# A change to a kernel

A Trainium2 kernel in Tile for eight cores. Each change is traced through the code before it is run; then its result is given, and at the end why.

## The inputs

From the reference program:

~~~python
D_MODEL = 1024
BATCH = 1
SEQ = 256
DEPTH = 4
CTX_LEN = 256
GRID_W = 64
N_MIXERS = 3
EPS = 1e-6
NA_HEADS = 16
NA_HEAD_DIM = D_MODEL // NA_HEADS
NA_KH = 8
NA_KW = 16
NA_SCALE = NA_HEAD_DIM ** -0.5
RET_HEADS = 4
RET_QK_DIM = D_MODEL // RET_HEADS
RET_V_DIM = 2 * D_MODEL // RET_HEADS
RET_CHUNK = 128
ROPE_BASE = 10000.0
CONV_WIDTH = 31
FFN_HIDDEN = 2816
FFN_CONV_WIDTH = 3
N_NA_LAYERS = (DEPTH + 2) // 3
N_RET_LAYERS = (DEPTH + 1) // 3
N_CONV_LAYERS = DEPTH // 3
kernel_name = 'hybrid_na_retnet_conformer_dit'
F32 = jnp.float32
~~~

The reference program's inputs, by name, type and shape, before any split over the cores:

~~~text
x: bfloat16 [1, 256, 1024]
c: bfloat16 [1, 1024]
ctx: bfloat16 [1, 256, 1024]
c_ctx: bfloat16 [1024]
ada_w: bfloat16 [4, 1024, 6144]
ada_b: bfloat16 [4, 6144]
norm_mix: bfloat16 [4, 1024]
norm_ffn: bfloat16 [4, 1024]
na_w_qkv: bfloat16 [2, 1024, 3072]
na_w_o: bfloat16 [2, 1024, 1024]
na_q_gain: bfloat16 [2, 64]
na_k_gain: bfloat16 [2, 64]
na_rpb: bfloat16 [2, 16, 15, 31]
ret_w_q: bfloat16 [1, 1024, 1024]
ret_w_k: bfloat16 [1, 1024, 1024]
ret_w_v: bfloat16 [1, 1024, 2048]
ret_w_g: bfloat16 [1, 1024, 2048]
ret_w_o: bfloat16 [1, 2048, 1024]
ret_gn_gain: bfloat16 [1, 2048]
ret_decay_logit: bfloat16 [1, 2, 4]
cv_w_pw1: bfloat16 [1, 1024, 2048]
cv_b_pw1: bfloat16 [1, 2048]
cv_w_dw: bfloat16 [1, 31, 1024]
cv_b_dw: bfloat16 [1, 1024]
cv_ln_g: bfloat16 [1, 1024]
cv_ln_b: bfloat16 [1, 1024]
cv_w_pw2: bfloat16 [1, 1024, 1024]
cv_b_pw2: bfloat16 [1, 1024]
ffn_w_up: bfloat16 [4, 1024, 5632]
ffn_w_dw: bfloat16 [4, 3, 2816]
ffn_b_dw: bfloat16 [4, 2816]
ffn_w_down: bfloat16 [4, 2816, 1024]
~~~

## The kernel

This version passes the check below. Parts that the changes do not touch are left out, as marked.

~~~python
import numpy as np
import concourse.bass as bass
from concourse import mybir
BF = mybir.dt.bfloat16
FH = mybir.dt.float16
F32 = mybir.dt.float32
ACT = mybir.ActivationFunctionType
OP = mybir.AluOpType
AX = mybir.AxisListType
ALL = ("core_a", "core_b", "hbm")
PAIR = ("core_a", "core_b")
GROUPS = [list(range(8))]
EPS = 1e-6
HID = 352
MT = [(0, 128), (128, 128), (256, 96)]
def input_shard_spec():
    return {
        "x": (None, None, ALL), "c": (None, ALL), "ctx": (None, None, ALL), "c_ctx": (ALL,),
        "ada_w": (None, ALL, None),
        "norm_mix": (None, ALL), "norm_ffn": (None, ALL),
        "na_w_o": (None, None, ALL), "na_rpb": (None, ALL, None, None),
        "ret_w_q": (None, None, PAIR), "ret_w_k": (None, None, PAIR),
# ... lines 23 to 29 left out
    }
def MANUAL(E):
    return {E.PE, E.Pool, E.DVE, E.Activation}
def _tables():
# ... lines 34 to 56 left out
def kernel(tc, ins, outs):
    K(tc, ins, outs).run()
class K:
    def __init__(self, tc, ins, outs):
        self.tc, self.nc, self.ins, self.out = tc, tc.nc, ins, outs[0]
    def run(self):
        tc = self.tc
        with tc.sbuf_pool(name="cst", bufs=1) as self.cp, \
# ... lines 65 to 68 left out
            self.big = {s: [self.cp.tile([128, 8, 256], FH, name=f"big_{s}{b}") for b in range(2)] for s in "cx"}
            self.small = {s: [self.cp.tile([128, 8, 4], F32, name=f"small_{s}{b}") for b in range(2)] for s in "cx"}
            self.nbig = {"c": 0, "x": 0}
            self.nsmall = {"c": 0, "x": 0}
            self.adad = [self.cp.tile([128, 8, 12], F32, name=f"adad{l}") for l in range(4)]
            outsb = [t[:] for d in (self.big, self.small) for s in "cx" for t in d[s]] + [t[:] for t in self.adad]
            with tc.collective(replica_groups=GROUPS, shared_outs=outsb, sems=56) as self.cc:
                self.isem = 0
                self.body()
    def bcast(self, dst, src, **kw):
        sem = self.cc.sems[self.isem]
        self.isem += 1
        inc = self.cc.remote_dma_broadcast_einops(dst, src, remote_sem=sem, **kw)
        self.cc.wait_inc(sem, inc, acquire=[dst])
    def nextbig(self, s):
        t = self.big[s][self.nbig[s] % 2]
        self.nbig[s] += 1
        return t
    def gather(self, s, src):
        d = self.nextbig(s)
        v = d[:] if src.dtype == FH else d[:].bitcast(src.dtype)
        self.bcast(v, src, repeat="R p f -> S p R f")
        return v
    def gather_small(self, s, src, n):
        d = self.small[s][self.nsmall[s] % 2]
        self.nsmall[s] += 1
        self.bcast(d[:, :, 0:n], src, repeat="R p f -> S p R f")
        return d
    def load(self, dst, src):
        i = self.nc.sync.dma_start(out=dst, in_=src)
        if len(self.loads) >= 3:
            self.tc.add_manual_dep(i.ins, self.loads[-3].ins.name,
                                   mybir.DependencyInfo(mybir.DependencyClass.Sync, mybir.DependencyReason.DATA), reason="pace")
        self.loads.append(i)
        return i
    def body(self):
        nc, cp, ap, ins = self.nc, self.cp, self.ap, self.ins
# ... lines 106 to 113 left out
        cin = cp.tile([128, 2], BF, name="cin")
# ... lines 115 to 117 left out
        for s, n in (("c", "ctx"), ("x", "x")):
            xin[s] = cp.tile([128, 2, 128], BF, name=f"xin_{s}")
            nc.scalar.dma_start(out=xin[s][:], in_=ins[n][0, :, :].rearrange("(t p) d -> p t d", p=128))
        identf = cp.tile([128, 128], F32, name="identf")
        nc.scalar.dma_start(out=identf[:], in_=tb1[:, :])
        self.adaw = {}
        self.ada_load(0)
        NV = 69
        vin = cp.tile([NV, 128], BF, name="vin")
# ... lines 127 to 137 left out
        fin = cp.tile([16, HID], BF, name="fin")
        w.dma_start(out=fin[0:12, :], in_=ins["ffn_w_dw"][:, :, :].rearrange("l t c -> (l t) c"))
        w.dma_start(out=fin[12:16, :], in_=ins["ffn_b_dw"][:, :])
        gin = cp.tile([4, 128], BF, name="gin")
# ... lines 142 to 144 left out
        tb = cp.tile([128, 1024], F32, name="tbl")
        w.dma_start(out=tb[:, 0:256], in_=tb2[:, 0:256])
        raws = [self.bias_raw(j) for j in range(2)]
# ... lines 148 to 150 left out
        self.perc = cp.tile([128, 257], F32, name="perc")
        q.dma_start(out=self.perc[:], in_=tb3[:, :, :].rearrange("c p f -> p c f")[:, bass.ds(pid, 1), :])
        dl = cp.tile([128, 2], BF, name="dl")
        w.dma_start(out=dl[:], in_=bass.AP(tensor=self.ins["ret_decay_logit"], offset=0, ap=[[0, 128], [1, 2]]))
        self.identf = identf
        self.ident = cp.tile([128, 128], BF, name="ident")
        nc.vector.tensor_copy(out=self.ident[:], in_=identf[:])
        self.identh = cp.tile([128, 128], FH, name="identh")
        nc.vector.tensor_copy(out=self.identh[:], in_=identf[:])
        self.onecol = cp.tile([128, 1], BF, name="onecol")
        nc.vector.memset(self.onecol[:], 1.0)
        self.onecolf = cp.tile([128, 1], F32, name="onecolf")
        nc.vector.memset(self.onecolf[:], 1.0)
        self.mhalf = cp.tile([128, 4], F32, name="mhalf")
        nc.vector.memset(self.mhalf[:], -0.5)
        self.xs = {}
        for s in "cx":
            self.xs[s] = cp.tile([128, 256], F32, name=f"xs_{s}")
            p = self.pt.tile([128, 256], BF, name="ptp", tag="tp")
# ... lines 170 to 172 left out
        self.sc = cp.tile([128, 2], FH, name="sc")
        nc.scalar.activation(out=self.sc[:], in_=cin[:], func=ACT.Silu)
        self.mod, self.am = {}, {}
        rs0 = {s: self.norm_stats(s) for s in "cx"}
        p = self.pt.tile([128, 256], BF, name="ptp", tag="tp")
        nc.tensor.transpose(p[:, 0:NV], vin[:, :], self.ident[0:NV, 0:NV])
        self.vec = cp.tile([128, NV], F32, name="vec")
        nc.vector.tensor_copy(out=self.vec[:], in_=p[:, 0:NV])
        self.ada_fin(0, self.ada_mm(0))
        h = {t: self.norm_apply(t, 0, 0, rs0[t]) for t in "cx"}
        p = self.pt.tile([128, 256], BF, name="ptp", tag="tp")
        self.dw = cp.tile([128, 3, 16], F32, name="dw")
# ... lines 185 to 187 left out
        p = self.pt.tile([128, 256], BF, name="ptp", tag="tp")
        nc.tensor.transpose(p[:, 0:4], gin[:, :], self.ident[0:4, 0:4])
        g4 = cp.tile([128, 4], F32, name="g4")
        nc.vector.tensor_copy(out=g4[:], in_=p[:, 0:4])
        self.qkg = cp.tile([128, 2], F32, name="qkg")
        nc.vector.scalar_tensor_tensor(out=self.qkg[:], in0=g4[:, 0:2], scalar=0.125, in1=g4[:, 2:4], op0=OP.mult, op1=OP.mult)
        self.rev = cp.tile([128, 128], BF, name="rev")
# ... lines 195 to 198 left out
        for s in "cx":
            for m in range(3):
                t = cp.tile([128, 258], F32, name=f"upad_{s}{m}")
# ... lines 202 to 205 left out
        for s in "cx":
            t = self.cp.tile([128, 286], BF, name=f"cpad_{s}")
# ... lines 208 to 210 left out
        self.load_ffn(0)
        self.ada_load(1)
        self.load_ret()
        self.load_ffn(1)
        self.ada_load(2)
        self.load_conv()
        self.load_ffn(2)
        self.ada_load(3)
        self.load_na(1)
        self.load_ffn(3)
        self.flags = set()
        E = mybir.EngineType
        with self.tc.manual_schedule(engines=MANUAL(E)):
            self.merge({"c": self.stream("c", h["c"]), "x": self.stream("x", h["x"]), "f": self.filler(raws, dl)})
        p = self.pm.tile([128, 512], F32, name="pmm", tag="mm")
        for t in range(2):
            nc.tensor.transpose(p[:, t * 128:t * 128 + 128], self.xs["x"][:, t * 128:t * 128 + 128], identf[:])
        ob = ap.tile([128, 256], BF, name="ob")
        nc.vector.tensor_copy(out=ob[:], in_=p[:, 0:256])
        fin_ = self.gather("x", ob[:])
        for t in range(2):
            eng = nc.sync if t == 0 else nc.scalar
            eng.dma_start(out=self.out[0, t * 128:t * 128 + 128, :].rearrange("p (r c) -> p r c", r=8),
                          in_=fin_[:, :, t * 128:t * 128 + 128])
    def merge(self, gens):
        now = 0.0
        ready = {g: 0.0 for g in gens}
        ready["f"] = 0.0
        blocked = {}
        pend = dict(gens)
        while pend:
            cand = []
            for g in pend:
                need = blocked.get(g)
                if need and not need <= self.flags:
                    continue
                cand.append((max(ready[g], now) + (0.6 if g == "f" else 0.0), "cxf".index(g), g))
            if not cand:
                raise RuntimeError(f"stuck {blocked} {sorted(self.flags)}")
            g = min(cand)[2]
            now = max(now, ready[g])
            try:
                pe, wait, *need = next(pend[g])
            except StopIteration:
                del pend[g]
                continue
            blocked[g] = set(need)
            now += pe
            ready[g] = now + wait
    def stream(self, s, h):
        for l in range(4):
            if l in (0, 3):
                yield from self.na_s(s, l // 3, h)
                if l == 3 and s == "c":
                    return
            elif l == 1:
                yield from self.ret_s(s, h)
            else:
                yield from self.conv_s(s, h)
            h = yield from self.norm_s(s, l, 1)
            yield from self.ffn_s(s, l, h)
            if l < 3:
                h = yield from self.norm_s(s, l + 1, 0)
    def filler(self, raws, dl):
        for l in range(1, 4):
            yield 0.0, 0.0, f"ffn{l - 1}c"
            src = self.ada_mm(l)
            yield 2.5, 0.5
            self.ada_fin(l, src)
            self.flags.add(f"mod{l}")
            yield 0.0, 0.0
            if l == 1:
                self.build_bias(1, raws[1])
                yield 0.0, 1.0
                self.ret_masks(dl)
                self.flags.add("masks")
                yield 0.0, 1.0
                self.build_diag()
                self.flags.add("diag")
                yield 0.0, 1.0
    def ada_load(self, l):
        w = self.wp.tile([128, 6144], BF, name="adaw", tag="adaw", bufs=1)
        for i in range(4):
            self.load(w[:, i * 1536:i * 1536 + 1536], self.ins["ada_w"][l, :, i * 1536:i * 1536 + 1536])
        self.adaw[l] = w
    def ada(self, l):
        self.ada_fin(l, self.ada_mm(l))
    def ada_mm(self, l):
        nc, cp = self.nc, self.cp
        w = self.adaw[l]
        p = self.pm.tile([128, 512], F32, name="pmm", tag="mm")
        for t in range(48):
            nc.tensor.matmul(p[:, t * 2:t * 2 + 2], lhsT=w[:, t * 128:t * 128 + 128], rhs=self.sc[:], start=True, stop=True)
        src = self.ap.tile([128, 8, 6, 2], F32, name="adas", bufs=1)
        nc.vector.tensor_copy(out=src[:].rearrange("p s j v -> p j s v"),
                              in_=p[:, 0:96].rearrange("p (j s v) -> p j s v", j=6, s=8))
        return src
    def ada_fin(self, l, src):
        nc, cp = self.nc, self.cp
        d = self.adad[l]
        self.bcast(d[:], src[:].rearrange("p s j v -> p s (j v)"), rearrange="R p S f -> S p R f")
        mod = cp.tile([128, 6, 2], F32, name=f"mod{l}")
        nc.vector.tensor_reduce(out=mod[:].rearrange("p j v -> p (j v)"), in_=d[:].rearrange("p r f -> p f r"), axis=AX.X, op=OP.add)
        nc.vector.tensor_tensor(out=mod[:], in0=mod[:],
                                in1=self.vec[:, l * 6:l * 6 + 6].unsqueeze(2).to_broadcast([128, 6, 2]), op=OP.add)
        am = cp.tile([128, 2, 2], F32, name=f"am{l}")
        for i, (sc, nv) in enumerate(((1, 24 + l), (4, 28 + l))):
            nc.vector.tensor_scalar(out=am[:, i, :], in0=mod[:, sc, :], scalar1=1.0, scalar2=self.vec[:, nv:nv + 1],
                                    op0=OP.add, op1=OP.mult)
        self.mod[l], self.am[l] = mod, am
    @staticmethod
    def v(s):
        return 0 if s == "x" else 1
    def norm(self, s, l, which):
        return self.norm_apply(s, l, which, self.norm_stats(s))
    def norms(self, st, l, which):
        rs = {s: self.norm_stats(s) for s in st}
        return {s: self.norm_apply(s, l, which, rs[s]) for s in st}
    def norm_s(self, s, l, which):
        yield 0.0, 0.9
        g = self.norm_parts(s)
        next(g)
        yield 0.05, 2.6, *([f"mod{l}"] if l and not which else [])
        pb = next(g)
        h = self.norm_apply(s, l, which, pb)
        yield 0.5, 3.6
        return h
    def norm_stats(self, s):
        g = self.norm_parts(s)
        next(g)
        return next(g)
    def norm_parts(self, s):
        nc, ap = self.nc, self.ap
        xs = self.xs[s]
        sq = ap.tile([128, 256], BF, name="sq", tag=f"sq{s}", bufs=1)
        nc.scalar.activation(out=sq[:], in_=xs[:], func=ACT.Square)
        p = self.pt.tile([128, 256], F32, name="ptp", tag="tp")
        for t in range(2):
            nc.tensor.matmul(p[:, t:t + 1], lhsT=sq[:, t * 128:t * 128 + 128], rhs=self.onecol[:], start=True, stop=True)
        ss = ap.tile([128, 2], F32, name="ss", tag=f"ss{s}")
        nc.vector.tensor_copy(out=ss[:], in_=p[:, 0:2])
        d = self.gather_small(s, ss[:], 2)
        yield None
        tot = ap.tile([128, 2], F32, name="tot", tag=f"tot{s}")
        nc.vector.tensor_reduce(out=tot[:], in_=d[:, :, 0:2].rearrange("p r f -> p f r"), axis=AX.X, op=OP.add)
        nc.vector.tensor_scalar(out=tot[:], in0=tot[:], scalar1=1.0 / 1024, scalar2=EPS, op0=OP.mult, op1=OP.add)
        rs = ap.tile([128, 2], F32, name="rs", tag=f"rs{s}")
        nc.gpsimd.tensor_tensor(out=rs[:], in0=tot[:], in1=self.mhalf[:, 0:2], op=OP.pow)
        pb = self.pt.tile([128, 256], F32, name="ptp", tag="tp")
        for t in range(2):
            nc.tensor.matmul(pb[:, t * 128:t * 128 + 128], lhsT=rs[:, t:t + 1].to_broadcast([128, 128]), rhs=self.identf[:],
                             start=True, stop=True)
        yield pb
    def norm_apply(self, s, l, which, pb):
        nc, ap = self.nc, self.ap
        xs, v = self.xs[s], self.v(s)
        tmp = ap.tile([128, 256], F32, name="ntmp", tag=f"ntmp{s}", bufs=1)
        nc.vector.scalar_tensor_tensor(out=tmp[:], in0=pb[:], scalar=self.am[l][:, which, v:v + 1], in1=xs[:],
                                       op0=OP.mult, op1=OP.mult)
        hs = ap.tile([128, 256], FH, name="hs", tag=f"hs{s}")
        nc.vector.tensor_scalar(out=hs[:], in0=tmp[:], scalar1=self.mod[l][:, 3 * which, v:v + 1], scalar2=None, op0=OP.add)
        return self.gather(s, hs[:])
    def residual(self, s, l, j, p):
        v = self.v(s)
        xs = self.xs[s]
        self.nc.vector.scalar_tensor_tensor(out=xs[:], in0=p, scalar=self.mod[l][:, j, v:v + 1], in1=xs[:],
                                            op0=OP.mult, op1=OP.add)
    def load_ffn(self, l):
        ins, pid = self.ins, self.pid
        wu = self.wp.tile([128, 8, 2 * HID], BF, name="wup", tag="wup", bufs=2)
        for hf in range(2):
            for j in range(2):
                self.load(wu[:, hf * 4:hf * 4 + 4, j * HID:j * HID + HID],
                          ins["ffn_w_up"][l, hf * 512:hf * 512 + 512, :].rearrange("(k p) c -> p k c", p=128)[:, :, bass.ds(pid * HID + j * 2816, HID)])
        wd = self.wp.tile([128, 3, 1024], BF, name="wdn", tag="wdn", bufs=2)
        self.load(wd[:, 0:2, :], ins["ffn_w_down"][l, 0:256, :].rearrange("(k p) c -> p k c", p=128))
        self.load(wd[0:96, 2, :], ins["ffn_w_down"][l, 256:352, :])
        if not hasattr(self, "wffn"):
            self.wffn = {}
        self.wffn[l] = (wu, wd)
    def ffn_s(self, s, l, h):
        nc, ap = self.nc, self.ap
        wu, wd = self.wffn[l]
        prod = ap.tile([128, 3, 256], BF, name="prod", tag=f"prod{s}", bufs=1)
        for m, (o, w) in enumerate(MT):
            p = self.pm.tile([128, 512], F32, name="pmm", tag="mm")
# ... lines 397 to 402 left out
            t = ap.tile([128, 256], F32, name="ct", tag="ct", bufs=3)
# ... lines 404 to 409 left out
            g = ap.tile([128, 256], F32, name="cg", tag="cg", bufs=3)
# ... lines 411 to 414 left out
        y = ap.tile([128, 8, 256], BF, name="ysb", tag=f"ysb{s}", bufs=1)
        for c2 in range(4):
            p = self.pm.tile([128, 512], F32, name="pmm", tag="mm")
# ... lines 418 to 425 left out
        d = self.nextbig(s)[:].bitcast(BF)
        self.bcast(d, y[:], rearrange="R p S f -> S p R f")
        yield 0.65, 3.2
        p = self.pm.tile([128, 512], F32, name="pmm", tag="mm")
# ... lines 430 to 433 left out
    def evac(self, out, in_, i):
        if i % 2 == 0:
            self.nc.vector.tensor_copy(out=out, in_=in_)
        else:
            self.nc.scalar.activation(out=out, in_=in_, func=ACT.Copy)
    def load_na(self, j):
        ins, pid = self.ins, self.pid
        wq = self.wp.tile([128, 8, 384], BF, name="wqkv", tag="wqkv", bufs=1)
        for i in range(3):
            self.load(wq[:, :, i * 128:i * 128 + 128],
                      ins["na_w_qkv"][j, :, :].rearrange("(k p) c -> p k c", p=128)[:, :, bass.ds(pid * 128 + i * 1024, 128)])
        wo = self.wp.tile([128, 8, 128], BF, name="wo", tag="wo", bufs=1)
        self.load(wo[:], ins["na_w_o"][j, :, :].rearrange("(k p) c -> p k c", p=128))
        self.wna = getattr(self, 'wna', {})
        self.wna[j] = (wq, wo)
    def bias_raw(self, j):
        nc = self.nc
        raw = self.ap.tile([128, 2, 6, 64], BF, name="braw", tag="hq", bufs=2)
        r = self.ins["na_rpb"]
        for h in range(2):
            for par in range(2):
                off = (j * 2 + h) * 465 + (7 - par - 2) * 31 - 48
                self.nc.sync.dma_start(out=raw[par * 64:par * 64 + 64, h, :, :],
                                       in_=bass.AP(tensor=r, offset=off, ap=[[1, 64], [31, 6], [1, 64]]))
        return raw
    def build_bias(self, j, raw):
        nc = self.nc
        b = self.cp.tile([128, 2, 6, 64], BF, name=f"bias{j}")
        m01 = self.tbl[:, 128:192].unsqueeze(1).to_broadcast([128, 12, 64])
        mneg = self.tbl[:, 192:256].unsqueeze(1).to_broadcast([128, 12, 64])
        rv = raw[:].rearrange("p h a b -> p (h a) b")
        nc.vector.tensor_tensor(out=rv, in0=rv, in1=m01, op=OP.mult)
        nc.vector.tensor_tensor(out=b[:].rearrange("p h a b -> p (h a) b"), in0=rv, in1=mneg, op=OP.add)
        self.bias[j] = b
    def na_s(self, s, j, h):
# ... lines 469 to 472 left out
        if s == "c":
            self.nak, self.nav = {}, {}
        qT = ap.tile([128, 256], FH, name="qT", tag=f"qT{s}", bufs=1)
        kT = ap.tile([128, 256], FH, name="kT", tag=f"kT{s}", bufs=1)
        vv = ap.tile([128, 2, 128], BF, name="vv", tag=f"vv{s}", bufs=1)
        self.nak[s], self.nav[s] = kT, vv
        sq = ap.tile([128, 2, 256], F32, name="qsq", tag="qsq", bufs=1)
        ms = ap.tile([128, 2, 4], F32, name="qms", tag=f"qms{s}", bufs=1)
        rs = ap.tile([128, 2, 4], F32, name="qrs", tag=f"qrs{s}", bufs=1)
        ps = []
        for t in range(2):
            p = self.pm.tile([128, 512], F32, name="pmm", tag="mm")
            ps.append(p)
            for k in range(8):
                nc.tensor.matmul(p[:, 0:384], lhsT=h[:, k, t * 128:t * 128 + 128], rhs=wq[:, k, :], start=(k == 0), stop=(k == 7))
            nc.scalar.activation(out=sq[:, t, :], in_=p[:, 0:256], func=ACT.Square, scale=0.125)
            nc.vector.tensor_reduce(out=ms[:, t, :], in_=sq[:, t, :].rearrange("p (g d) -> p g d", g=4), axis=AX.X, op=OP.add)
            nc.vector.tensor_scalar(out=ms[:, t, :], in0=ms[:, t, :], scalar1=EPS, scalar2=None, op0=OP.add)
            nc.gpsimd.tensor_tensor(out=rs[:, t, :], in0=ms[:, t, :], in1=self.mhalf[:], op=OP.pow)
            nc.scalar.activation(out=vv[:, t, :], in_=p[:, 256:384], func=ACT.Copy)
            yield 1.3, (1.0 if t else 0.0)
        for t in range(2):
            p = ps[t]
            qk = ap.tile([128, 256], FH, name="qkn", tag="rqT", bufs=2)
# ... lines 497 to 500 left out
            pp = self.pt.tile([128, 256], FH, name="ptp", tag="tp")
# ... lines 502 to 505 left out
            if t == 1:
                self.flags.add(f"nakv{j}{s}")
            yield 0.12, (0.6 if t else 0.3), *([f"nakv{j}c"] if t else [])
        if l == 3 and s == "c":
            return
        keys = ["x", "c"] if s == "x" else ["c"]
        nk = 256 * len(keys)
        PT = [ap.tile([128, 4, 256], FH, name="PT", tag=f"PT{hd}", bufs=1) for hd in range(2)]
        Ps = {}
        for hd in range(2):
            b0 = hd * 64
            for t in range(2):
                p = self.pm.tile([128, 512], F32, name="pmm", tag="mm")
                for ki, ks in enumerate(keys):
                    has_bias = ks == "x"
                    nc.tensor.matmul(p[:, ki * 256:ki * 256 + 256], lhsT=qT[b0:b0 + 64, t * 128:t * 128 + 128],
                                     rhs=self.nak[ks][b0:b0 + 64, :], start=True, stop=not has_bias)
                    if has_bias:
                        nc.tensor.matmul(p[:, ki * 256:ki * 256 + 256], lhsT=self.rev[:], rhs=bias[:, hd, 2 - 2 * t:6 - 2 * t, :].rearrange("p a b -> p (a b)"), start=False, stop=True)
                mx = ap.tile([128, 1], F32, name="mx", tag="mx", bufs=4)
                nc.vector.tensor_reduce(out=mx[:], in_=p[:, 0:nk], axis=AX.X, op=OP.max, negate=True)
                sm = ap.tile([128, 1], F32, name="sm", tag="sm", bufs=4)
                P = ap.tile([128, nk], FH, name="P", tag=f"P{s}", bufs=4)
                nc.scalar.activation(out=P[:, 0:nk], in_=p[:, 0:nk], func=ACT.Exp, bias=mx[:], scale=1.0, accum_out=sm[:])
                Ps[hd, t] = (P, sm)
                yield 0.35 if nk == 512 else 0.12, 0.0
        for hd in range(2):
            for t in range(2):
# ... lines 534 to 537 left out
                pp = self.pt.tile([128, 512], FH, name="ptp", tag="tp")
                for kt in range(nk // 128):
                    nc.tensor.transpose(pp[:, kt * 128:kt * 128 + 128], P[:, kt * 128:kt * 128 + 128], self.identh[:])
                self.evac(PT[hd][:, 0:nk // 128, t * 128:t * 128 + 128], pp[:, 0:nk].rearrange("p (a b) -> p a b", b=128), hd + t)
                yield 0.25 if nk == 512 else 0.12, 0.0
        yield 0.0, 0.7
        po = self.pm.tile([128, 512], F32, name="pmm", tag="mm")
        for hd in range(2):
            b0 = hd * 64
            for kt in range(nk // 128):
                nc.tensor.matmul(po[b0:b0 + 64, 0:256], lhsT=self.nav[keys[kt // 2]][:, kt % 2, b0:b0 + 64], rhs=PT[hd][:, kt, :],
                                 start=(kt == 0), stop=(kt == nk // 128 - 1))
        oT = ap.tile([128, 256], BF, name="oT", tag=f"oT{s}", bufs=1)
        nc.scalar.activation(out=oT[:], in_=po[:, 0:256], func=ACT.Copy)
        od = self.gather(s, oT[:])
        yield 0.9 if nk == 512 else 0.45, 3.2
        p = self.pm.tile([128, 512], F32, name="pmm", tag="mm")
# ... lines 555 to 558 left out
    def load_ret(self):
        ins = self.ins
        self.wret = {}
        for n, c in (("k", 256), ("q", 256), ("v", 512), ("g", 512)):
            w = self.wp.tile([128, 8, c], BF, name=f"wr{n}")
            for hf in range(c // 256):
                kk = 8 // (c // 256)
                self.load(w[:, hf * kk:hf * kk + kk, :], ins[f"ret_w_{n}"][0, hf * kk * 128:(hf + 1) * kk * 128, :].rearrange("(k p) c -> p k c", p=128))
            self.wret[n] = w
        w = self.wp.tile([128, 4, 1024], BF, name="wro")
        for hf in range(2):
            self.load(w[:, hf * 2:hf * 2 + 2, :], ins["ret_w_o"][0, hf * 256:hf * 256 + 256, :].rearrange("(k p) c -> p k c", p=128))
        self.wret["o"] = w
        self.gn = self.cp.tile([128, 512], BF, name="gn")
        self.load(self.gn[:], bass.AP(tensor=ins["ret_gn_gain"], offset=0, ap=[[0, 128], [1, 512]]))
    def ret_masks(self, dl):
        nc, cp, ap = self.nc, self.cp, self.ap
        g = nc.vector
        ng = cp.tile([128, 2], F32, name="lg_n")
        ab = cp.tile([128, 2], F32, name="lg_a")
        lg = cp.tile([128, 2], F32, name="lg")
        g.tensor_scalar(out=ng[:], in0=dl[:], scalar1=-1.0, scalar2=None, op0=OP.mult)
        nc.vector.tensor_tensor(out=ab[:], in0=ng[:], in1=dl[:], op=OP.min)
        nc.scalar.activation(out=ab[:], in_=ab[:], func=ACT.Exp)
        nc.scalar.activation(out=ab[:], in_=ab[:], func=ACT.Ln, bias=self.onecolf[:])
        g.tensor_scalar(out=ng[:], in0=dl[:], scalar1=0.0, scalar2=None, op0=OP.min)
        g.tensor_tensor(out=lg[:], in0=ng[:], in1=ab[:], op=OP.subtract)
        d = ap.tile([128, 256], F32, name="rd", tag="ct", bufs=3)
        e = ap.tile([128, 256], F32, name="re", tag="ct", bufs=3)
        t1 = ap.tile([128, 256], F32, name="rt1", tag="cg", bufs=3)
        m = ap.tile([128, 256], F32, name="rm", tag="cg", bufs=3)
        M = cp.tile([128, 4, 128], F32, name="retM")
        Mc = M[:, 0:2, :].rearrange("p a b -> p (a b)")
        Ms = M[:, 2:4, :].rearrange("p a b -> p (a b)")
        off = self.perc[:, 256:257]
        g.tensor_scalar(out=d[:], in0=self.tbl[:, 256:512], scalar1=off, scalar2=None, op0=OP.add)
        g.tensor_scalar(out=e[:], in0=d[:], scalar1=0.0, scalar2=None, op0=OP.max)
        nc.scalar.activation(out=Ms, in_=e[:], func=ACT.Exp, scale=lg[:, 0:1])
        g.tensor_scalar(out=m[:], in0=d[:], scalar1=0.0, scalar2=0.0625, op0=OP.is_ge, op1=OP.mult)
        g.tensor_tensor(out=Ms, in0=Ms, in1=m[:], op=OP.mult)
        g.tensor_scalar(out=e[:], in0=d[:], scalar1=-1.0, scalar2=0.0, op0=OP.mult, op1=OP.max)
        nc.scalar.activation(out=t1[:], in_=e[:], func=ACT.Exp, scale=lg[:, 1:2])
        g.tensor_scalar(out=m[:], in0=d[:], scalar1=0.0, scalar2=0.0625, op0=OP.is_le, op1=OP.mult)
        g.tensor_tensor(out=t1[:], in0=t1[:], in1=m[:], op=OP.mult)
        g.tensor_tensor(out=Ms, in0=Ms, in1=t1[:], op=OP.add)
        g.tensor_scalar(out=e[:], in0=d[:], scalar1=256.0, scalar2=None, op0=OP.add)
        nc.scalar.activation(out=Mc, in_=e[:], func=ACT.Exp, scale=lg[:, 0:1])
        g.tensor_scalar(out=e[:], in0=d[:], scalar1=-1.0, scalar2=256.0, op0=OP.mult, op1=OP.add)
        nc.scalar.activation(out=t1[:], in_=e[:], func=ACT.Exp, scale=lg[:, 1:2])
        g.tensor_tensor(out=Mc, in0=Mc, in1=t1[:], op=OP.add)
        g.tensor_scalar(out=Mc, in0=Mc, scalar1=0.0625, scalar2=None, op0=OP.mult)
        self.retM = M
    def rope(self, out, p, cos, sin, n):
        nc, ap = self.nc, self.ap
        a = ap.tile([128, 2, 256], F32, name="ropa", tag="PT0", bufs=1)
        b = ap.tile([128, 2, 256], F32, name="ropb", tag="PT1", bufs=1)
        pv = p[:, 0:2 * n].rearrange("p (h n) -> p h n", h=2)
        nc.vector.tensor_tensor(out=a[:, :, 0:n], in0=pv, in1=cos.unsqueeze(1).to_broadcast([128, 2, n]), op=OP.mult)
        nc.vector.tensor_tensor(out=b[:, :, 0:n], in0=pv, in1=sin.unsqueeze(1).to_broadcast([128, 2, n]), op=OP.mult)
        nc.vector.tensor_tensor(out=out[:, 0, :], in0=a[:, 0, 0:n], in1=b[:, 1, 0:n], op=OP.subtract)
        nc.vector.tensor_tensor(out=out[:, 1, :], in0=b[:, 0, 0:n], in1=a[:, 1, 0:n], op=OP.add)
    def ret_s(self, s, h):
        nc, ap = self.nc, self.ap
        w = self.wret
        if s == "c":
            self.rk, self.rv_ = {}, {}
            self.half = nc.vector.partition_id() & 1
        half = self.half
        kT, V, y = self.rk, self.rv_, {}
        hq = ap.tile([128, 8, 128], FH, name="hq", tag="hq", bufs=2)
        nc.vector.tensor_copy(out=hq[:], in_=h[:, :, bass.ds(half * 128, 128)])
        p = self.pm.tile([128, 512], F32, name="pmm", tag="mm")
        for dt in range(2):
# ... lines 632 to 635 left out
        kT[s] = ap.tile([128, 2, 256], BF, name="rkT", tag=f"rkT{s}", bufs=1)
# ... lines 637 to 640 left out
        p = self.pm.tile([128, 512], F32, name="pmm", tag="mm")
# ... lines 642 to 646 left out
        qT = ap.tile([128, 2, 128], BF, name="rqT", tag="rqT", bufs=2)
# ... lines 648 to 651 left out
        V[s] = ap.tile([128, 2, 512], BF, name="rV", tag=f"rV{s}", bufs=1)
        for t in range(2):
            p = self.pm.tile([128, 512], F32, name="pmm", tag="mm")
# ... lines 655 to 658 left out
        p = self.pm.tile([128, 512], F32, name="pmm", tag="mm")
        for k in range(8):
            nc.tensor.matmul(p[:], lhsT=hq[:, k, :], rhs=w["g"][:, k, :], start=(k == 0), stop=(k == 7))
        sg = ap.tile([128, 512], BF, name="rsg", tag="rsg", bufs=2)
# ... lines 663 to 667 left out
        keys = ["c", "x"] if s == "x" else ["c"]
        nt = 2 * len(keys)
        p = self.pm.tile([128, 512], F32, name="pmm", tag="mm")
        for kt in range(nt):
# ... lines 672 to 674 left out
        PT = ap.tile([128, 4, 128], BF, name="rPT", tag="rPT", bufs=2)
        m0 = 4 - nt
        M = self.retM[:, m0:4, :]
        nc.vector.tensor_tensor(out=PT[:, 0:nt, :], in0=p[:, 0:nt * 128].rearrange("p (a b) -> p a b", b=128), in1=M, op=OP.mult)
        yield nt * 0.12, 0.8
        p = self.pm.tile([128, 512], F32, name="pmm", tag="mm")
        for kt in range(nt):
            nc.tensor.matmul(p[:], lhsT=PT[:, kt, :], rhs=V[keys[kt // 2]][:, kt % 2, :], start=(kt == 0), stop=(kt == nt - 1))
        st = ap.tile([128, 6], F32, name="rst", tag="rst", bufs=2)
        nc.vector.bn_stats(out=st[:], in_=p[:])
        mv = ap.tile([128, 2], F32, name="rmv", tag="rmv", bufs=2)
        nc.vector.bn_aggr(out=mv[:], in_=st[:])
        ve = ap.tile([128, 1], F32, name="rve", tag="rve", bufs=2)
        nc.vector.tensor_scalar(out=ve[:], in0=mv[:, 1:2], scalar1=EPS, scalar2=None, op0=OP.add)
        rs = ap.tile([128, 1], F32, name="rrs", tag="rrs", bufs=2)
        nc.gpsimd.tensor_tensor(out=rs[:], in0=ve[:], in1=self.mhalf[:, 0:1], op=OP.pow)
        on = ap.tile([128, 512], BF, name="ron", tag="ron", bufs=2)
# ... lines 692 to 694 left out
        pp = self.pt.tile([128, 512], BF, name="ptp", tag="tp")
        for vt in range(4):
            nc.tensor.transpose(pp[:, vt * 128:vt * 128 + 128], on[:, vt * 128:vt * 128 + 128], self.ident[:])
        zT = ap.tile([128, 4, 128], BF, name="rzT", tag="rzT", bufs=2)
        nc.scalar.activation(out=zT[:].rearrange("p a b -> p (a b)"), in_=pp[:], func=ACT.Copy)
        yield 0.22, 0.8
        y[s] = ap.tile([128, 8, 128], BF, name="ryb", tag=f"ysb{s}", bufs=1)
        for c4 in range(2):
            p = self.pm.tile([128, 512], F32, name="pmm", tag="mm")
# ... lines 704 to 711 left out
        d = self.nextbig(s)[:].bitcast(BF)
        self.bcast(d[:, 0:4, :].rearrange("p a (b f) -> p (a b) f", b=2), y[s][:], rearrange="R p S f -> S p R f")
        yield 1.06, 2.6
        p = self.pm.tile([128, 512], F32, name="pmm", tag="mm")
# ... lines 716 to 719 left out
    def load_conv(self):
        nc, ins, pid = self.nc, self.ins, self.pid
        w1 = self.wp.tile([128, 8, 256], BF, name="wpw1")
        for i in range(2):
            self.load(w1[:, :, i * 128:i * 128 + 128],
                      ins["cv_w_pw1"][0, :, :].rearrange("(k p) c -> p k c", p=128)[:, :, bass.ds(pid * 128 + i * 1024, 128)])
        w2 = self.wp.tile([128, 8, 128], BF, name="wpw2")
        self.load(w2[:], ins["cv_w_pw2"][0, :, :].rearrange("(k p) c -> p k c", p=128))
        diag = self.wp.tile([128, 31, 128], BF, name="diag")
        self.wcv = (w1, w2, diag)
    def build_diag(self):
        diag = self.wcv[2]
        for t in range(31):
            self.nc.vector.tensor_scalar(out=diag[:, t, :], in0=self.ident[:], scalar1=self.vec[:, 36 + t:37 + t], scalar2=None, op0=OP.mult)
    def conv_s(self, s, h):
        nc, ap = self.nc, self.ap
        w1, w2, diag = self.wcv
        vec = self.vec
        p = self.pm.tile([128, 512], F32, name="pmm", tag="mm")
        for i in (1, 0):
            for k in range(8):
                nc.tensor.matmul(p[:, i * 256:i * 256 + 256], lhsT=w1[:, k, i * 128:i * 128 + 128], rhs=h[:, k, :],
                                 start=(k == 0), stop=(k == 7))
            if i:
                yield 0.9, 0.0
        sg = ap.tile([128, 256], F32, name="csg", tag="rsg", bufs=2)
        nc.scalar.activation(out=sg[:], in_=p[:, 256:512], func=ACT.Sigmoid, bias=vec[:, 68:69])
        nc.vector.scalar_tensor_tensor(out=self.cpad[s][:, 15:271], in0=p[:, 0:256], scalar=vec[:, 67:68], in1=sg[:],
                                       op0=OP.add, op1=OP.mult)
        yield 0.9, 0.7, "diag"
        p = self.pm.tile([128, 512], F32, name="pmm", tag="mm")
        for t in range(31):
            nc.tensor.matmul(p[:, 0:256], lhsT=diag[:, t, :], rhs=self.cpad[s][:, t:t + 256], start=(t == 0), stop=(t == 30))
            if t in (7, 15, 23):
                yield 0.87, 0.0
        uc = ap.tile([128, 256], F32, name="cuc", tag="rPT", bufs=2)
        nc.vector.tensor_scalar(out=uc[:], in0=p[:, 0:256], scalar1=vec[:, 32:33], scalar2=None, op0=OP.add)
        sq = ap.tile([128, 256], F32, name="csq", tag="ron", bufs=2)
        nc.scalar.activation(out=sq[:], in_=p[:, 0:256], func=ACT.Square, bias=vec[:, 32:33])
        yield 0.87, 0.7
        pst = self.pt.tile([128, 256], F32, name="ptp", tag="tp")
        for t in range(2):
            nc.tensor.matmul(pst[:, t:t + 1], lhsT=uc[:, t * 128:t * 128 + 128], rhs=self.onecolf[:], start=True, stop=True)
            nc.tensor.matmul(pst[:, 2 + t:3 + t], lhsT=sq[:, t * 128:t * 128 + 128], rhs=self.onecolf[:], start=True, stop=True)
        ss = ap.tile([128, 4], F32, name="css", tag="css", bufs=2)
        nc.vector.tensor_copy(out=ss[:], in_=pst[:, 0:4])
        d = self.gather_small(s, ss[:], 4)
        tot = ap.tile([128, 4], F32, name="ctot", tag="ctot", bufs=2)
        nc.vector.tensor_reduce(out=tot[:], in_=d[:].rearrange("p r f -> p f r"), axis=AX.X, op=OP.add)
        nc.vector.tensor_scalar(out=tot[:], in0=tot[:], scalar1=1.0 / 1024, scalar2=None, op0=OP.mult)
        m2 = ap.tile([128, 2], F32, name="cm2", tag="cm2", bufs=2)
        nc.vector.tensor_tensor(out=m2[:], in0=tot[:, 0:2], in1=tot[:, 0:2], op=OP.mult)
        nc.vector.scalar_tensor_tensor(out=m2[:], in0=tot[:, 2:4], scalar=EPS, in1=m2[:], op0=OP.add, op1=OP.subtract)
        rs = ap.tile([128, 2], F32, name="crs", tag="crs", bufs=2)
        nc.gpsimd.tensor_tensor(out=rs[:], in0=m2[:], in1=self.mhalf[:, 0:2], op=OP.pow)
        yield 0.1, 3.0
        pb = self.pm.tile([128, 512], F32, name="pmm", tag="mm")
        for t in range(2):
            nc.tensor.matmul(pb[:, t * 128:t * 128 + 128], lhsT=tot[:, t:t + 1].to_broadcast([128, 128]), rhs=self.identf[:], start=True, stop=True)
        for t in range(2):
            nc.tensor.matmul(pb[:, 256 + t * 128:256 + t * 128 + 128], lhsT=rs[:, t:t + 1].to_broadcast([128, 128]), rhs=self.identf[:], start=True, stop=True)
        nc.vector.tensor_tensor(out=uc[:], in0=uc[:], in1=pb[:, 0:256], op=OP.subtract)
        nc.vector.tensor_tensor(out=uc[:], in0=uc[:], in1=pb[:, 256:512], op=OP.mult)
        sl = ap.tile([128, 256], BF, name="csl", tag=f"csl{s}", bufs=1)
        nc.scalar.activation(out=sl[:], in_=uc[:], func=ACT.Silu, scale=vec[:, 33:34], bias=vec[:, 34:35])
        d = self.gather(s, sl[:])
        yield 0.85, 4.2
        p = self.pm.tile([128, 512], F32, name="pmm", tag="mm")
        for k in range(8):
            nc.tensor.matmul(p[:, 0:256], lhsT=w2[:, k, :], rhs=d[:, k, :], start=(k == 0), stop=(k == 7))
        yb = ap.tile([128, 256], F32, name="cyb", tag="rzT", bufs=2)
        nc.vector.tensor_scalar(out=yb[:], in0=p[:, 0:256], scalar1=vec[:, 35:36], scalar2=None, op0=OP.add)
        self.residual(s, 2, 2, yb[:])
        yield 0.9, 0.4
~~~

## The check

Each version is built for the chip and then run in the instruction-level simulator with its race detector on. The run must end, and the outputs must be finite and agree with the reference within bounds. A version can fail by a data race, a semaphore race, a deadlock, NaN or inf, wrong values, a read of memory that it has not written, or a refusal by the build. The simulator fills memory that was never written with NaN and refuses most reads of bytes that still belong to an earlier tile. Tile gives a tile its slot at its first write; tiles of one tag take their slots in the order in which the code first writes them, while other ready work may be reordered; a deadlock over slots is found when the kernel is built.

## Change 1, to the kernel above

~~~diff
--- before.py
+++ after.py
@@ -74,7 +74,8 @@
             outsb = [t[:] for d in (self.big, self.small) for s in "cx" for t in d[s]] + [t[:] for t in self.adad]
             with tc.collective(replica_groups=GROUPS, shared_outs=outsb, sems=56) as self.cc:
                 self.isem = 0
-                self.body()
+                with tc.manual_schedule(engines=MANUAL(mybir.EngineType)):
+                    self.body()
     def bcast(self, dst, src, **kw):
         sem = self.cc.sems[self.isem]
         self.isem += 1
@@ -173,12 +174,17 @@
         self.sc = cp.tile([128, 2], FH, name="sc")
         nc.scalar.activation(out=self.sc[:], in_=cin[:], func=ACT.Silu)
         self.mod, self.am = {}, {}
-        rs0 = {s: self.norm_stats(s) for s in "cx"}
+        np_ = {s: self.norm_parts(s) for s in "cx"}
+        for s in "cx":
+            next(np_[s])
+        src = self.ada_mm(0)
+        self.ada_send(0, src)
+        rs0 = {s: next(np_[s]) for s in "cx"}
         p = self.pt.tile([128, 256], BF, name="ptp", tag="tp")
         nc.tensor.transpose(p[:, 0:NV], vin[:, :], self.ident[0:NV, 0:NV])
         self.vec = cp.tile([128, NV], F32, name="vec")
         nc.vector.tensor_copy(out=self.vec[:], in_=p[:, 0:NV])
-        self.ada_fin(0, self.ada_mm(0))
+        self.ada_fin(0)
         h = {t: self.norm_apply(t, 0, 0, rs0[t]) for t in "cx"}
         p = self.pt.tile([128, 256], BF, name="ptp", tag="tp")
         self.dw = cp.tile([128, 3, 16], F32, name="dw")
@@ -213,15 +219,15 @@
         self.load_ret()
         self.load_ffn(1)
         self.ada_load(2)
+        self.load_na(1)
         self.load_conv()
+        self.ada_load(3)
         self.load_ffn(2)
-        self.ada_load(3)
-        self.load_na(1)
         self.load_ffn(3)
         self.flags = set()
-        E = mybir.EngineType
-        with self.tc.manual_schedule(engines=MANUAL(E)):
-            self.merge({"c": self.stream("c", h["c"]), "x": self.stream("x", h["x"]), "f": self.filler(raws, dl)})
+        self.nak, self.nav, self.rk, self.rv_ = {}, {}, {}, {}
+        self.half = nc.vector.partition_id() & 1
+        self.merge({"c": self.stream("c", h["c"]), "x": self.stream("x", h["x"]), "f": self.filler(raws, dl)})
         p = self.pm.tile([128, 512], F32, name="pmm", tag="mm")
         for t in range(2):
             nc.tensor.transpose(p[:, t * 128:t * 128 + 128], self.xs["x"][:, t * 128:t * 128 + 128], identf[:])
@@ -233,9 +239,8 @@
             eng.dma_start(out=self.out[0, t * 128:t * 128 + 128, :].rearrange("p (r c) -> p r c", r=8),
                           in_=fin_[:, :, t * 128:t * 128 + 128])
     def merge(self, gens):
-        now = 0.0
-        ready = {g: 0.0 for g in gens}
-        ready["f"] = 0.0
+        now = dma = 0.0
+        ready = {"c": 0.0, "x": 1.4, "f": 3.0}
         blocked = {}
         pend = dict(gens)
         while pend:
@@ -244,7 +249,7 @@
                 need = blocked.get(g)
                 if need and not need <= self.flags:
                     continue
-                cand.append((max(ready[g], now) + (0.6 if g == "f" else 0.0), "cxf".index(g), g))
+                cand.append((max(ready[g], now) + (0.6 if g == "f" else 0.0), "xcf".index(g), g))
             if not cand:
                 raise RuntimeError(f"stuck {blocked} {sorted(self.flags)}")
             g = min(cand)[2]
@@ -255,8 +260,12 @@
                 del pend[g]
                 continue
             blocked[g] = set(need)
-            now += pe
-            ready[g] = now + wait
+            now += pe * 1.22
+            if isinstance(wait, tuple):
+                dma = max(dma, now + wait[0]) + wait[1]
+                ready[g] = dma + wait[2]
+            else:
+                ready[g] = now + wait
     def stream(self, s, h):
         for l in range(4):
             if l in (0, 3):
@@ -272,22 +281,26 @@
             if l < 3:
                 h = yield from self.norm_s(s, l + 1, 0)
     def filler(self, raws, dl):
+        yield 0.0, 0.0, "attn0x"
         for l in range(1, 4):
-            yield 0.0, 0.0, f"ffn{l - 1}c"
             src = self.ada_mm(l)
-            yield 2.5, 0.5
-            self.ada_fin(l, src)
+            self.ada_send(l, src)
+            yield 2.0, 4.0
+            self.ada_fin(l)
             self.flags.add(f"mod{l}")
-            yield 0.0, 0.0
             if l == 1:
-                self.build_bias(1, raws[1])
                 yield 0.0, 1.0
                 self.ret_masks(dl)
                 self.flags.add("masks")
-                yield 0.0, 1.0
-                self.build_diag()
+                yield 0.0, 1.0, "ffn0x"
+                self.build_bias(1, raws[1])
+                yield 0.0, 0.0, "ffn0x"
+            elif l == 2:
+                for t in range(0, 31, 4):
+                    yield 0.0, 2.0
+                    self.build_diag(t, min(t + 4, 31))
                 self.flags.add("diag")
-                yield 0.0, 1.0
+                yield 0.0, 0.0, "ffn1x"
     def ada_load(self, l):
         w = self.wp.tile([128, 6144], BF, name="adaw", tag="adaw", bufs=1)
         for i in range(4):
@@ -305,10 +318,11 @@
         nc.vector.tensor_copy(out=src[:].rearrange("p s j v -> p j s v"),
                               in_=p[:, 0:96].rearrange("p (j s v) -> p j s v", j=6, s=8))
         return src
-    def ada_fin(self, l, src):
+    def ada_send(self, l, src):
+        self.bcast(self.adad[l][:], src[:].rearrange("p s j v -> p s (j v)"), rearrange="R p S f -> S p R f")
+    def ada_fin(self, l):
         nc, cp = self.nc, self.cp
         d = self.adad[l]
-        self.bcast(d[:], src[:].rearrange("p s j v -> p s (j v)"), rearrange="R p S f -> S p R f")
         mod = cp.tile([128, 6, 2], F32, name=f"mod{l}")
         nc.vector.tensor_reduce(out=mod[:].rearrange("p j v -> p (j v)"), in_=d[:].rearrange("p r f -> p f r"), axis=AX.X, op=OP.add)
         nc.vector.tensor_tensor(out=mod[:], in0=mod[:],
@@ -327,13 +341,13 @@
         rs = {s: self.norm_stats(s) for s in st}
         return {s: self.norm_apply(s, l, which, rs[s]) for s in st}
     def norm_s(self, s, l, which):
-        yield 0.0, 0.9
+        yield 0.0, 1.25
         g = self.norm_parts(s)
         next(g)
-        yield 0.05, 2.6, *([f"mod{l}"] if l and not which else [])
+        yield 0.05, (0.85, 0.05, 1.6), *([f"mod{l}"] if l and not which else [])
         pb = next(g)
         h = self.norm_apply(s, l, which, pb)
-        yield 0.5, 3.6
+        yield 0.7, (1.6, 1.46, 0.35)
         return h
     def norm_stats(self, s):
         g = self.norm_parts(s)
@@ -425,7 +439,7 @@
                 yield 0.65, 0.0
         d = self.nextbig(s)[:].bitcast(BF)
         self.bcast(d, y[:], rearrange="R p S f -> S p R f")
-        yield 0.65, 3.2
+        yield 0.65, (1.3, 1.46, 0.35)
         p = self.pm.tile([128, 512], F32, name="pmm", tag="mm")
         for r in range(8):
             nc.tensor.matmul(p[:, 0:256], lhsT=self.ident[:], rhs=d[:, r, :], start=(r == 0), stop=(r == 7))
@@ -470,12 +484,10 @@
         l = 3 * j
         wq, wo = self.wna[j]
         bias = self.bias[j]
-        if s == "c":
-            self.nak, self.nav = {}, {}
         qT = ap.tile([128, 256], FH, name="qT", tag=f"qT{s}", bufs=1)
         kT = ap.tile([128, 256], FH, name="kT", tag=f"kT{s}", bufs=1)
         vv = ap.tile([128, 2, 128], BF, name="vv", tag=f"vv{s}", bufs=1)
-        self.nak[s], self.nav[s] = kT, vv
+        self.nak[j, s], self.nav[j, s] = kT, vv
         sq = ap.tile([128, 2, 256], F32, name="qsq", tag="qsq", bufs=1)
         ms = ap.tile([128, 2, 4], F32, name="qms", tag=f"qms{s}", bufs=1)
         rs = ap.tile([128, 2, 4], F32, name="qrs", tag=f"qrs{s}", bufs=1)
@@ -519,7 +531,7 @@
                 for ki, ks in enumerate(keys):
                     has_bias = ks == "x"
                     nc.tensor.matmul(p[:, ki * 256:ki * 256 + 256], lhsT=qT[b0:b0 + 64, t * 128:t * 128 + 128],
-                                     rhs=self.nak[ks][b0:b0 + 64, :], start=True, stop=not has_bias)
+                                     rhs=self.nak[j, ks][b0:b0 + 64, :], start=True, stop=not has_bias)
                     if has_bias:
                         nc.tensor.matmul(p[:, ki * 256:ki * 256 + 256], lhsT=self.rev[:], rhs=bias[:, hd, 2 - 2 * t:6 - 2 * t, :].rearrange("p a b -> p (a b)"), start=False, stop=True)
                 mx = ap.tile([128, 1], F32, name="mx", tag="mx", bufs=4)
@@ -545,12 +557,13 @@
         for hd in range(2):
             b0 = hd * 64
             for kt in range(nk // 128):
-                nc.tensor.matmul(po[b0:b0 + 64, 0:256], lhsT=self.nav[keys[kt // 2]][:, kt % 2, b0:b0 + 64], rhs=PT[hd][:, kt, :],
+                nc.tensor.matmul(po[b0:b0 + 64, 0:256], lhsT=self.nav[j, keys[kt // 2]][:, kt % 2, b0:b0 + 64], rhs=PT[hd][:, kt, :],
                                  start=(kt == 0), stop=(kt == nk // 128 - 1))
+        self.flags.add(f"attn{j}{s}")
         oT = ap.tile([128, 256], BF, name="oT", tag=f"oT{s}", bufs=1)
         nc.scalar.activation(out=oT[:], in_=po[:, 0:256], func=ACT.Copy)
         od = self.gather(s, oT[:])
-        yield 0.9 if nk == 512 else 0.45, 3.2
+        yield 0.9 if nk == 512 else 0.45, (1.2, 1.46, 0.35)
         p = self.pm.tile([128, 512], F32, name="pmm", tag="mm")
         for k in range(8):
             nc.tensor.matmul(p[:, 0:256], lhsT=wo[:, k, :], rhs=od[:, k, :], start=(k == 0), stop=(k == 7))
@@ -620,9 +633,6 @@
     def ret_s(self, s, h):
         nc, ap = self.nc, self.ap
         w = self.wret
-        if s == "c":
-            self.rk, self.rv_ = {}, {}
-            self.half = nc.vector.partition_id() & 1
         half = self.half
         kT, V, y = self.rk, self.rv_, {}
         hq = ap.tile([128, 8, 128], FH, name="hq", tag="hq", bufs=2)
@@ -711,7 +721,7 @@
                 yield 1.06, 0.0
         d = self.nextbig(s)[:].bitcast(BF)
         self.bcast(d[:, 0:4, :].rearrange("p a (b f) -> p (a b) f", b=2), y[s][:], rearrange="R p S f -> S p R f")
-        yield 1.06, 2.6
+        yield 1.06, (1.3, 0.73, 0.35)
         p = self.pm.tile([128, 512], F32, name="pmm", tag="mm")
         for r in range(4):
             nc.tensor.matmul(p[:, 0:256], lhsT=self.ident[:], rhs=d[:, r, :], start=(r == 0), stop=(r == 3))
@@ -727,9 +737,9 @@
         self.load(w2[:], ins["cv_w_pw2"][0, :, :].rearrange("(k p) c -> p k c", p=128))
         diag = self.wp.tile([128, 31, 128], BF, name="diag")
         self.wcv = (w1, w2, diag)
-    def build_diag(self):
+    def build_diag(self, lo, hi):
         diag = self.wcv[2]
-        for t in range(31):
+        for t in range(lo, hi):
             self.nc.vector.tensor_scalar(out=diag[:, t, :], in0=self.ident[:], scalar1=self.vec[:, 36 + t:37 + t], scalar2=None, op0=OP.mult)
     def conv_s(self, s, h):
         nc, ap = self.nc, self.ap
@@ -772,7 +782,7 @@
         nc.vector.scalar_tensor_tensor(out=m2[:], in0=tot[:, 2:4], scalar=EPS, in1=m2[:], op0=OP.add, op1=OP.subtract)
         rs = ap.tile([128, 2], F32, name="crs", tag="crs", bufs=2)
         nc.gpsimd.tensor_tensor(out=rs[:], in0=m2[:], in1=self.mhalf[:, 0:2], op=OP.pow)
-        yield 0.1, 3.0
+        yield 0.1, (0.85, 0.05, 2.0)
         pb = self.pm.tile([128, 512], F32, name="pmm", tag="mm")
         for t in range(2):
             nc.tensor.matmul(pb[:, t * 128:t * 128 + 128], lhsT=tot[:, t:t + 1].to_broadcast([128, 128]), rhs=self.identf[:], start=True, stop=True)
@@ -783,7 +793,7 @@
         sl = ap.tile([128, 256], BF, name="csl", tag=f"csl{s}", bufs=1)
         nc.scalar.activation(out=sl[:], in_=uc[:], func=ACT.Silu, scale=vec[:, 33:34], bias=vec[:, 34:35])
         d = self.gather(s, sl[:])
-        yield 0.85, 4.2
+        yield 0.85, (2.2, 1.46, 0.35)
         p = self.pm.tile([128, 512], F32, name="pmm", tag="mm")
         for k in range(8):
             nc.tensor.matmul(p[:, 0:256], lhsT=w2[:, k, :], rhs=d[:, k, :], start=(k == 0), stop=(k == 7))
~~~

### Trace

1. Hunks in order.
- `run`: `body()` now runs inside `manual_schedule(engines=MANUAL(...))`, so PE, Pool, DVE and Activation keep code order throughout.
- `body` start: `norm_parts` is split, with `ada_mm(0)` and `ada_send(0, src)` placed between the halves. This touches pt/pm PSUM tiles, `adas` and `adad[0]`.
- Loads: `load_na(1)` moves before `load_conv`, and `ada_load(3)` before `load_ffn(2)`.
- `nak/nav/rk/rv_` and `half` are created once before `merge`.
- `merge`: new `ready = {"c": 0.0, "x": 1.4, "f": 3.0}`, tie order `"xcf"`, PE factor 1.22, tuple waits.
- `filler`: gated on `attn0x`, `ffn0x`, `ffn1x`; `build_diag(lo, hi)` is built in pieces.
- `ada_fin` is split into `ada_send` and `ada_fin`.
- `na_s`: keys become `(j, s)` and a flag `attn{j}{s}` is added. `ret_s` loses its set-up. Several yields change numbers.

2. Prologue. Is a name read before it is written? `ada_send(0, src)` broadcasts into `adad[0]`; `ada_fin(0)` reads `d = self.adad[l]` after `vec` is evacuated from PSUM. `bcast` carries `wait_inc(sem, inc, acquire=[dst])`, so the reduce follows the arrival. Each generator is advanced exactly twice, yielding `None` and then `pb`. The names hold.

3. PSUM in the prologue under fixed order. Two `pb` tiles stay live while the `vec` transpose takes another `ptp`. `pb` is released by `norm_apply`, which reads `am`, which reads `vec`. The version before has the same data chain: two `pb` live, then the transpose, then `norm_apply` needing `vec`. Any pt count that let that chain run lets this one run. The pools' `bufs` are in the lines of `run` left out.

4. Load chain. Can the new order of slot waits close on itself? `ada_load(2)` waits for `ada_mm(1)`. That is issued after `attn0x` and needs only `ada_load(1)`, whose slot `ada_mm(0)` freed. `load_na(1)` waits for both streams' layer-0 `wo` matmuls, which need no later load. `ada_load(3)` waits for `ada_mm(2)`, whose weights come earlier in the chain. `load_ffn(2)` waits for `ffn(0)` of both streams. No cycle appears in the printed lines.

5. Keys of `nak`. Readers use `self.nak[j, ks]` and `self.nav[j, keys[...]]`; writers set `self.nak[j, s], self.nav[j, s] = kT, vv` in the same function. For x the `c` entry is guarded by `nakv{j}c`. These agree.

6. `merge`, first trips by hand. In `na_s` the first yield is in the loop over t: `yield 1.3, (1.0 if t else 0.0)`. The diff's context accounts for the unpacking lines at the head of `na_s`, and `stream` enters `na_s` directly at l = 0.
- Trip 1: candidates c (0.0, 1), x (1.4, 0), f (3.6, 2). c is chosen and emits its t=0 block. `now += 1.3 * 1.22` gives 1.586, and `ready["c"] = 1.586`.
- Trip 2: x gives max(1.4, 1.586) = 1.586 with index 0; c gives 1.586 with index 1. The tie goes to x, which emits its t=0. now = 3.172, ready x = 3.172.
- Trip 3: x (3.172, 0), c (3.172, 1), f (3.772, 2). x again, t=1. now = 4.758, ready x = 5.758.
- Trip 4: c (4.758, 1), f (5.358, 2), x (5.758, 0). c emits its t=1.
So the emitted order is c t0, x t0, x t1, c t1.

7. The same trips before the change: both ready at 0.0, tie order `"cxf"`. c t0 gives now = 1.3 and ready c = 1.3, and the tie goes to c again, so c t1 comes before x t0. The new order is a real difference: x's projection now sits inside c's t-loop.

8. Which buffers does that interleaving share? `qT`, `kT`, `vv`, `qms` and `qrs` carry `{s}` in their tags. One does not: `sq = ap.tile([128, 2, 256], F32, name="qsq", tag="qsq", bufs=1)`. Each stream makes one such tile, written half by half: `nc.scalar.activation(out=sq[:, t, :], ..., func=ACT.Square, scale=0.125)`, then read by `tensor_reduce(... in_=sq[:, t, :] ...)`.
- c t0 writes c's `sq[:, 0]`, so c's tile takes the only `qsq` slot.
- x t0 makes the first write to x's `sq`. It needs that slot, which is released only after every accessor of c's tile.
- c's remaining accessors are the Square into `sq[:, 1]` and the reduce of it, both emitted at trip 4.

9. Could the engines get past this? Activation is in `MANUAL(E)`, so its order is code order: c Square t0, c `vv` copy t0, x Square t0, x `vv` t0, x Square t1, x `vv` t1, c Square t1. x Square t0 waits for c's reduce of t1 on DVE, and that reduce waits for c Square t1, which stands behind x Square t0 on the same engine. DVE cannot help, since c's t1 reduce needs Square's data. The wait closes on itself. If Activation and DVE were both free to reorder, c Square t1 and c's t1 reduce could move ahead, but the `manual_schedule` block forbids it. The cycle does not depend on timing: `merge` runs at trace time with constant numbers, and the slot wait follows from `bufs=1`.

10. PSUM in the same trips: four `mm` tiles are held (c t0, x t0, x t1, c t1). Whether pm has four slots is in the left-out lines, so nothing is claimed; step 9 stands alone.

11. Remaining places. `build_diag` pieces 0..4, 4..8, ..., 28..31 cover all 31 taps before `flags.add("diag")`. `"diag"` still gates the conv matmuls. The `ffn0x` and `ffn1x` flags would be set in left-out lines of `ffn_s`, so they are not judged. `retM` is built before `"masks"`. `half` is read on the vector engine, as its use in `hq` needs.

12. Weighing. The `qsq` cycle is certain on every schedule and is met when Tile allocates slots, before any simulated instruction could race or produce a value. No printed line shows an earlier build refusal. The forecast is a deadlock found at build: x's first Square waits for a slot that c can free only through an Activation instruction queued behind it.

Verdict before the run: it deadlocks (chance of passing: 4 in 100).

### Result

The version deadlocked.

~~~text
concourse.bass_interp.DeadlockException: Deadlock detected!
Tile adaw_393 (needed by I-394, InstDMACopy from kernel.py::99) is waiting for a slot of tag 'adaw' (without tag= or offset=, a tile's tag is its name) of pool 'wts' (bufs=1); all of that tag's slots are held by adaw_365.
Tile qsq_456 (needed by I-468, InstActivation from kernel.py::500) is waiting for a slot of tag 'qsq' (without tag= or offset=, a tile's tag is its name) of pool 'act' (bufs=1); all of that tag's slots are held by qsq_436.
If the tiles on a line above must be live at the same time, raise bufs= for their tag or give some of them another tag.
Core 0, ins I-397, InstDMACopy from kernel.py::99 deadlocked waiting for instruction I-394, InstDMACopy from kernel.py::99 to complete in instruction I-397
Core 0, ins I-399, InstDMACopy from kernel.py::99 deadlocked waiting for instruction I-395, InstDMACopy from kernel.py::99 to complete in instruction I-399
Core 0, ins I-406, InstDMACopy from kernel.py::99 deadlocked waiting for instruction I-401, InstDMACopy from kernels/tile_own_d0
~~~

## Trying a fix

Steps 8 and 9 found this: `qsq_456` is x's tile, `qsq_436` is c's, and I-468 is x's first Square. The `adaw` line follows, since filler waits behind `attn0x`. A per-t tile inside one segment cures it; per-stream tags would cost more SBUF.

~~~diff
--- before.py
+++ after.py
@@ -489,5 +489,4 @@
         vv = ap.tile([128, 2, 128], BF, name="vv", tag=f"vv{s}", bufs=1)
         self.nak[j, s], self.nav[j, s] = kT, vv
-        sq = ap.tile([128, 2, 256], F32, name="qsq", tag="qsq", bufs=1)
         ms = ap.tile([128, 2, 4], F32, name="qms", tag=f"qms{s}", bufs=1)
         rs = ap.tile([128, 2, 4], F32, name="qrs", tag=f"qrs{s}", bufs=1)
@@ -498,6 +497,7 @@
             for k in range(8):
                 nc.tensor.matmul(p[:, 0:384], lhsT=h[:, k, t * 128:t * 128 + 128], rhs=wq[:, k, :], start=(k == 0), stop=(k == 7))
-            nc.scalar.activation(out=sq[:, t, :], in_=p[:, 0:256], func=ACT.Square, scale=0.125)
-            nc.vector.tensor_reduce(out=ms[:, t, :], in_=sq[:, t, :].rearrange("p (g d) -> p g d", g=4), axis=AX.X, op=OP.add)
+            sq = ap.tile([128, 256], F32, name="qsq", tag="qsq", bufs=2)
+            nc.scalar.activation(out=sq[:], in_=p[:, 0:256], func=ACT.Square, scale=0.125)
+            nc.vector.tensor_reduce(out=ms[:, t, :], in_=sq[:].rearrange("p (g d) -> p g d", g=4), axis=AX.X, op=OP.add)
             nc.vector.tensor_scalar(out=ms[:, t, :], in0=ms[:, t, :], scalar1=EPS, scalar2=None, op0=OP.add)
             nc.gpsimd.tensor_tensor(out=rs[:, t, :], in0=ms[:, t, :], in1=self.mhalf[:], op=OP.pow)
~~~

Each `qsq` tile is now written and last read before the same yield, so no slot waits for a later segment in either stream. Two slots of 1 KiB take what one of 2 KiB took. The message names no `pmm` wait, so four `mm` tiles likely fit. The risks are a left-out use of `sq`, and a hidden second cycle over shared tags such as `hq`, where `raws[1]` is now released later. A pass is more likely than not. Chance of passing: 75 in 100.

The patched version deadlocked.

~~~text
concourse.bass_interp.DeadlockException: Deadlock detected!
Tile adaw_393 (needed by I-394, InstDMACopy from kernel.py::99) is waiting for a slot of tag 'adaw' (without tag= or offset=, a tile's tag is its name) of pool 'wts' (bufs=1); all of that tag's slots are held by adaw_365.
Tile PT_571 (needed by I-614, InstTensorCopy from kernel.py::450) is waiting for a slot of tag 'PT0' of pool 'act' (bufs=1); all of that tag's slots are held by PT_531.
Tile sm_598 (needed by I-600, InstActivation from kernel.py::541) is waiting for a slot of tag 'sm' (without tag= or offset=, a tile's tag is its name) of pool 'act' (bufs=4); all of that tag's slots are held by sm_557, sm_566, sm_584, sm_591.
If the tiles on a line above must be live at the same time, raise bufs= for their tag or give some of them another tag.
[cut]
~~~

### A second try, on top of the first

The first fault is gone: no `qsq` line remains. The cycle it hid shows, and the rest is cut. x's scores own `sm_557` and `sm_566`, seven-apart `sm_584`, `sm_591`, `sm_598` are c's. Two numbers before `PT_571` suggest that the left-out lines of the transpose loop likely normalise, then yield, which lets c in. c's evacuation I-614 on the vector queue needs `PT0`, held by `PT_531` until x's `po` matmuls; x's later normalisation stands behind I-614. c's Exp I-600 needs an `sm` slot freed by that same normalisation. `"xcf"` and the new costs set this order off. A repair must give each stream its own `sm` slots and c its own PT slots. c attends only in layer 0, so its two 1 KiB halves fit the two idle `rzT` slots.

~~~diff
--- before.py
+++ after.py
@@ -523,5 +523,8 @@
         keys = ["x", "c"] if s == "x" else ["c"]
         nk = 256 * len(keys)
-        PT = [ap.tile([128, 4, 256], FH, name="PT", tag=f"PT{hd}", bufs=1) for hd in range(2)]
+        if s == "x":
+            PT = [ap.tile([128, 4, 256], FH, name="PT", tag=f"PT{hd}", bufs=1) for hd in range(2)]
+        else:
+            PT = [ap.tile([128, 2, 256], FH, name="PT", tag="rzT", bufs=2) for hd in range(2)]
         Ps = {}
         for hd in range(2):
@@ -537,5 +540,5 @@
                 mx = ap.tile([128, 1], F32, name="mx", tag="mx", bufs=4)
                 nc.vector.tensor_reduce(out=mx[:], in_=p[:, 0:nk], axis=AX.X, op=OP.max, negate=True)
-                sm = ap.tile([128, 1], F32, name="sm", tag="sm", bufs=4)
+                sm = ap.tile([128, 1], F32, name="sm", tag=f"sm{s}", bufs=4)
                 P = ap.tile([128, nk], FH, name="P", tag=f"P{s}", bufs=4)
                 nc.scalar.activation(out=P[:, 0:nk], in_=p[:, 0:nk], func=ACT.Exp, bias=mx[:], scale=1.0, accum_out=sm[:])
~~~

Each stream writes four `sm` tiles into four slots of its own, and c's evacuations no longer wait for x's `po` matmuls. The `rzT` slots are next wanted in `ret_s`, well after c's attention, and both halves have exactly their size; only four tiny `sm` slots are added. The risk is one more cycle in segments whose yields are left out, chiefly `hq` beside `raws[1]`, or a wrong order later in the merge. A pass is somewhat more likely than not. Chance of passing: 68 in 100.

The patched version passed the check.

The patched version passed; it was not run on a chip. The pass confirms that both patches together cure the waits in the two messages, but neither the `sm` tag nor c's `rzT` tiles was run alone. That a repair must split both tags, as the second try says, is therefore not shown. The `PT0` wait closes a cycle by itself once x's normalisation stands behind I-614. The `sm` wait may only follow from it, since x's and c's next normalisations, each of which would free an `sm` slot, likely both stand behind I-614. The yield between normalising and transposing remains a guess at left-out lines. All of the change is kept; c's probabilities now share slots with `ret_s` and `conv_s`. `rope` still takes its tiles from the tags `PT0` and `PT1`.

## Why change 1 failed

The rule comes from Tile: a slot is freed only after every accessor of its tile, and `manual_schedule` keeps each listed engine in code order. A slot that one stream holds across a `yield` therefore closes a cycle when the other stream needs it first and the releasing instruction stands behind that need. Before the change the `"cxf"` tie ran c's two projection trips together, which protected the single `qsq` slot.

The same rule gives the second fault. One slot for each head's PT tile cannot serve c's evacuation I-614 while x still has to reach its `po` matmuls, if the normalisation that those matmuls need stands behind I-614 on the vector engine. The four shared `sm` slots ran out in the same place, with two held by each stream, but the run does not show whether they would close a cycle without the `PT0` wait. The likely yield inside the transpose loop lets the streams mix there; that they did not mix so before the change is likely too, since its place and its costs are not printed.

The build stops while the instructions are being ordered, so no program exists and nothing reaches a chip.

The trace in hindsight. The forecast of a deadlock was right, and by a cause that the message names. Steps 6 to 9 decided it, and they hold: the trips recount correctly (1.586, 3.172, 4.758, x ready at 5.758), as does the old order in step 7.

The trace was not complete. Step 8 compared the buffers that the projection trips share and went no further into `na_s`, where the tag `sm` and the tags `PT0` and `PT1` also carry no stream. The run of the first patch showed that cycle. Their declarations are printed; the order of the merge there rests on left-out lines.

Step 4 found no closed cycle among the loads, and the runs agree: the `adaw` line stood in both failures and the patched version passed with the load order unchanged, so it was a consequence.

Step 10 rested on left-out lines; the patched version passed with the pools' counts untouched. Step 11 left `ffn0x` and `ffn1x` unjudged; the pass shows that both gates open.

To carry over. When a change alters the order in which generators are interleaved under `manual_schedule`, run the merge by hand through the whole generator, and check every tag shared between streams whose tiles stay live across a `yield`. Either its `bufs` covers what all the streams hold at once, or the instructions that free a slot, and all that these need, must not stand behind the instruction that waits for it.
